# A change to a kernel

A Trainium2 kernel in Tile. Each change is traced through the code before it is run; then its result is given, and at the end why.

## The inputs

From the reference program:

~~~python
D_MODEL = 2048
BATCH = 1
SEQ = 256
DEPTH = 2
CHUNK = 64
RET_HEADS = 8
RET_HEAD_DIM = D_MODEL // 16
RET_WIDTH = RET_HEADS * RET_HEAD_DIM
LRU_WIDTH = D_MODEL // 2
LRU_GROUPS = 16
LRU_GROUP_DIM = LRU_WIDTH // LRU_GROUPS
CONV_W = 4
LRU_C = 8.0
MIX_WIDTH = RET_WIDTH + LRU_WIDTH
IN_WIDTH = 4 * RET_WIDTH + 2 * LRU_WIDTH
D_FF = ((8 * D_MODEL // 3 + 255) // 256) * 256
ROPE_BASE = 10000.0
EPS = 1e-6
kernel_name = "hybrid_retention_rglru_swiglu"
_drawn_inputs = setup_inputs
def setup_inputs(seed: int = 0) -> dict:
    key = jax.random.key(seed)
    ks = jax.random.split(key, 20)
    f32 = jnp.float32
    def nrm(k, shape, scale):
        return jax.random.normal(k, shape, f32) * scale
    def gain(k, shape):
        return 1.0 + 0.02 * jax.random.normal(k, shape, f32)
    u = jax.random.uniform(ks[13], (DEPTH, LRU_WIDTH), f32, 0.9, 0.999)
    a0 = u ** (1.0 / LRU_C)
    lam = jnp.log(a0) - jnp.log1p(-a0)
    return {
        "x": nrm(ks[0], (BATCH, SEQ, D_MODEL), 1.0),
        "norm1_g": gain(ks[1], (DEPTH, D_MODEL)),
        "w_in": nrm(ks[2], (DEPTH, D_MODEL, IN_WIDTH), D_MODEL ** -0.5),
        "ret_gn_g": gain(ks[3], (DEPTH, RET_WIDTH)),
        "lru_conv_w": nrm(ks[4], (DEPTH, CONV_W, LRU_WIDTH), CONV_W ** -0.5),
        "lru_conv_b": nrm(ks[5], (DEPTH, LRU_WIDTH), 0.01),
        "lru_wa": nrm(ks[6], (DEPTH, LRU_GROUPS, LRU_GROUP_DIM, LRU_GROUP_DIM), LRU_GROUP_DIM ** -0.5),
        "lru_ba": nrm(ks[7], (DEPTH, LRU_WIDTH), 0.01),
        "lru_wx": nrm(ks[8], (DEPTH, LRU_GROUPS, LRU_GROUP_DIM, LRU_GROUP_DIM), LRU_GROUP_DIM ** -0.5),
        "lru_bx": nrm(ks[9], (DEPTH, LRU_WIDTH), 0.01),
        "lru_lambda": lam,
        "lru_norm_g": gain(ks[10], (DEPTH, LRU_WIDTH)),
        "w_out": nrm(ks[11], (DEPTH, MIX_WIDTH, D_MODEL), MIX_WIDTH ** -0.5),
        "norm2_g": gain(ks[12], (DEPTH, D_MODEL)),
        "ffn_w_gate": nrm(ks[14], (DEPTH, D_MODEL, D_FF), D_MODEL ** -0.5),
        "ffn_w_up": nrm(ks[15], (DEPTH, D_MODEL, D_FF), D_MODEL ** -0.5),
        "ffn_w_down": nrm(ks[16], (DEPTH, D_FF, D_MODEL), D_FF ** -0.5),
        "final_g": gain(ks[17], (D_MODEL,)),
    }
def setup_inputs(seed=0):
    import zlib
    import numpy as np
    out = dict(_drawn_inputs(seed))
    spreads = {}
    factors = {'ret_gn_g': 5.821,
     'lru_ba': 21.531,
     'lru_bx': 8.0,
     'lru_norm_g': 3.199,
     'norm2_g': 3.268,
     'final_g': 7.986}
    for name, (base, spread) in spreads.items():
        noise = np.random.default_rng([zlib.crc32(name.encode()), seed]).standard_normal(out[name].shape)
        drawn = base * np.exp(spread * noise) if base else spread * noise
        out[name] = __import__('jax').numpy.asarray(drawn.astype(out[name].dtype))
    for name, factor in factors.items():
        out[name] = (out[name] * factor).astype(out[name].dtype)
    return out
~~~

## The kernel

This version passes the check below. Lines that stand in the diff are not repeated here, as marked.

~~~python
import math
from contextlib import ExitStack
import numpy as np
import concourse.bass as bass
import concourse.tile as tile
from concourse import mybir
from concourse._compat import with_exitstack
from concourse.masks import make_identity
F32 = mybir.dt.float32
F32R = mybir.dt.float32r
AF = mybir.ActivationFunctionType
ALU = mybir.AluOpType
P = 128
T = 256
D = 2048
DEPTH = 2
KD = D // P
NH = 8
DK = 128
NL = 8
DFF = 5632
# ... lines 22 to 28 stand in the diff
    ("g1", DEPTH * KD),
    ("g2", DEPTH * KD),
    ("gn", DEPTH * NH),
    ("cw", DEPTH * 4 * NL),
    ("cb", DEPTH * NL),
    ("ba", DEPTH * NL),
    ("bx", DEPTH * NL),
    ("lam", DEPTH * NL),
    ("ng", DEPTH * NL),
    ("gf", KD),
):
    PARAMS[_name] = (_at, _n)
    _at += _n
NPAR = _at
class Ticks:
    def __init__(self):
        self.now = 0
        self.waiting = {}
    def after(self, n, fn):
        self.waiting.setdefault(self.now + n, []).append(fn)
    def tick(self):
        self.now += 1
        for fn in self.waiting.pop(self.now, []):
            fn()
    def drain(self):
        while self.waiting:
            self.tick()
class Unit:
    def __init__(self, src, width, blocks, done=None, begin=None):
        self.src, self.width, self.blocks = src, width, blocks
        self.done, self.begin = done, begin
        self.split_at = (0, 2)
@with_exitstack
def trunk(ctx: ExitStack, tc, a, out):
# ... lines 63 to 69 stand in the diff
    one_p = pool("one", 1)
    two_p = pool("two", 2)
# ... lines 72 to 88 stand in the diff
    units = []
    st = {}
    def pair(x_ap, scale=None):
        t = op_p.tile([P, 2, T], F32R, tag="op", name="op")
        if scale is None:
            S.activation(out=t[:, 0, :], in_=x_ap, func=AF.Copy)
            V.tensor_tensor(out=t[:, 1, :], in0=x_ap, in1=t[:, 0, :].bitcast(F32), op=ALU.subtract)
        else:
            S.activation(out=t[:, 0, :], in_=x_ap, func=AF.Copy, scale=scale)
            V.scalar_tensor_tensor(
                out=t[:, 1, :], in0=x_ap, scalar=scale, in1=t[:, 0, :].bitcast(F32),
# ... lines 100 to 124 stand in the diff
        def block(i):
            ks = order[i : i + 4]
            def run():
                if i == 0:
# ... lines 129 to 153 stand in the diff
            G.dma_start(out=c["d"], in_=a["decay"][h])
# ... lines 155 to 180 stand in the diff
            G.tensor_tensor(out=ve, in0=ve, in1=mhalf, op=ALU.pow)
            c["mv"], c["rs"] = mv, ve
            tk.after(2, normed)
        def normed():
            on = one_p.tile([P, 2, DK], F32, tag="on", name="on")
            for j in range(2):
                V.tensor_scalar(
                    out=on[:, j, :], in0=c["o"][:, j * DK : (j + 1) * DK],
                    scalar1=c["mv"][:, j, 0:1], scalar2=c["rs"][:, j : j + 1],
# ... lines 190 to 210 stand in the diff
        def x_begin():
            c["w"] = one_p.tile([P, 2, P], F32, tag="gw", name="gw")
            G.dma_start(out=c["w"], in_=a["gates"][l, n])
            c["x"] = tmp("xb", T + 3)
# ... lines 215 to 221 stand in the diff
            for j in range(3):
                V.scalar_tensor_tensor(
# ... lines 224 to 310 stand in the diff
                            hold["ps"] = [big_ps.tile([P, 512], F32, tag="big", name="v_ps") for _ in range(2)]
                        w = slice(kk * 512, (kk + 1) * 512)
                        x2 = st["h1", k]
                        for j in range(2):
                            t = slice(j * P, (j + 1) * P)
                            ps = hold["ps"][j]
                            PE.matmul(ps, lhsT=x2[:, 0, t], rhs=u.hi[:, w], start=k == 0, stop=False)
# ... lines 318 to 361 stand in the diff
                    rest()
                    first_done()
                u.blocks.insert(3, held)
                u.split_at = (4, 4)
            res.append(u)
        for t, (f0, nf) in enumerate(THIRDS):
# ... lines 368 to 380 stand in the diff
            for n in range(KD):
                def done(ps, n=n, t=t):
                    residual(n, ps)
                    if t == len(THIRDS) - 1:
# ... lines 385 to 478 stand in the diff
    ang = (np.arange(T, dtype=f)[:, None] * inv[None, :]).astype(f)
    cos, sin = np.cos(ang).T.astype(f), np.sin(ang).T.astype(f)
    rot = np.stack([np.concatenate([cos, cos]), np.concatenate([sin, -sin])], axis=1)
    log_g = np.log1p(-np.exp2(-5.0 - np.arange(NH)))
    n = np.arange(T)
    d = np.exp(log_g[:, None, None] * np.abs(n[:, None] - n[None, :]))
    d = d * (n[:, None] // CHUNK <= n[None, :] // CHUNK) * DK ** -0.5
    decay = np.concatenate([d[:, 0:128, :], d[:, 128:256, 128:256]], axis=2)
    return np.ascontiguousarray(rot, dtype=f), np.ascontiguousarray(decay, dtype=f)
def _columns(w, k0=0, nk=None):
    L, K, N = w.shape
    w = w.reshape(L, K // P, P, N // P, P)[:, k0 : (k0 + nk if nk else None)]
    w = w.transpose(0, 3, 2, 1, 4)
    return np.ascontiguousarray(w).reshape(L, N // P, P, -1)
def _lay_out(i):
    i = {k: np.asarray(v) for k, v in i.items()}
    a = {}
    a["x"] = np.ascontiguousarray(i["x"][0].reshape(T, KD, P).transpose(2, 1, 0))
    w = i["w_in"]
    R = NH * DK
    a["w_in"] = _columns(np.concatenate([w[:, :, : 2 * R], w[:, :, 3 * R :]], axis=2))
    v = w[:, :, 2 * R : 3 * R].reshape(DEPTH, 4, 4, P, 2, 512)
    a["w_v"] = np.ascontiguousarray(v.transpose(0, 4, 1, 3, 2, 5)).reshape(DEPTH, 2, 4, P, 2048)
    a["w_out"] = _columns(i["w_out"])
    a["w_gate"] = _columns(i["ffn_w_gate"])
    a["w_up"] = _columns(i["ffn_w_up"])
    for t, (f0, nf) in enumerate(THIRDS):
        a[f"w_down{t}"] = _columns(i["ffn_w_down"], f0, nf)
    g = np.zeros((DEPTH, NL, P, 2, P), np.float32)
    for j, name in enumerate(("lru_wa", "lru_wx")):
        for s in range(2):
            e = slice(64 * s, 64 * s + 64)
            g[:, :, e, j, e] = i[name][:, s::2]
    a["gates"] = g
    cols = {
        "g1": i["norm1_g"], "g2": i["norm2_g"], "gn": i["ret_gn_g"], "cw": i["lru_conv_w"],
        "cb": i["lru_conv_b"], "ba": i["lru_ba"], "bx": i["lru_bx"], "lam": i["lru_lambda"],
        "ng": i["lru_norm_g"], "gf": i["final_g"],
    }
    a["par"] = np.ascontiguousarray(np.concatenate([cols[k].reshape(-1, P) for k in PARAMS]).T)
    a["rot"], a["decay"] = _tables()
    return a
def kernel(**inputs):
    import concourse.bacc as bacc
    from concourse.bass_utils import run_bass_kernel_spmd
    nc = bacc.Bacc("TRN2", target_bir_lowering=False, num_devices=1)
    arrays = {f"in_{k}_dram": v for k, v in _lay_out(inputs).items()}
    aps = {
        k[3:-5]: nc.dram_tensor(k, v.shape, mybir.dt.from_np(v.dtype), kind="ExternalInput").ap()
        for k, v in arrays.items()
    }
    out = nc.dram_tensor("out_dram", (P, KD, T), F32, kind="ExternalOutput").ap()
    with tile.TileContext(nc) as tc:
        trunk(tc, aps, out)
    r = run_bass_kernel_spmd(nc, [arrays], core_ids=[0])
    got = np.asarray(r.results[0]["out_dram"])
    return np.ascontiguousarray(got.transpose(2, 1, 0)).reshape(1, T, D)
~~~

## The check

Each version is built for the chip and then run in the instruction-level simulator with its race detector on. The run must end, and the outputs must be finite and agree with the reference within bounds. A version can fail by a data race, a semaphore race, a deadlock, NaN or inf, wrong values, a read of memory that it has not written, or a refusal by the build. The simulator fills memory that was never written with NaN and refuses most reads of bytes that still belong to an earlier tile. Tile gives a tile its slot at its first write; tiles of one tag take their slots in the order in which the code first writes them, while other ready work may be reordered; a deadlock over slots is found when the kernel is built.

## Change 1, to the kernel above

~~~diff
--- before.py
+++ after.py
@@ -22,7 +22,9 @@
 NF = DFF // P
 CHUNK = 64
 EPS = 1e-6
-THIRDS = [(0, 16), (16, 16), (32, 12)]
+THIRDS = [(0, 15), (15, 15), (30, 14)]
+RAW = 3
+GELU = math.sqrt(2.0 / math.pi)
 PARAMS = {}
 _at = 0
 for _name, _n in (
@@ -63,7 +65,7 @@
     nc = tc.nc
     pool = lambda name, bufs, **k: ctx.enter_context(tc.tile_pool(name=name, bufs=bufs, **k))
     const = pool("const", 1)
-    raw_p = pool("raw", 4)
+    raw_p = pool("raw", RAW)
     hi_p = pool("whi", 3)
     lo_p = pool("wlo", 3)
     op_p = pool("ops", 32)
@@ -72,17 +74,19 @@
     big_ps = pool("big", 4, space=bass.MemoryType.PSUM)
     sm_ps = pool("sm", 4, space=bass.MemoryType.PSUM)
     V, S, G, PE = nc.vector, nc.scalar, nc.gpsimd, nc.tensor
+    TWO = {"mix", "sg", "low", "z", "la", "lw", "lg"}
     def tmp(tag, n=T, dtype=F32):
-        pool = two_p if tag in ("mix", "sg") else one_p
-        return pool.tile([P, n], dtype, tag=tag, name=tag)
+        return (two_p if tag in TWO else one_p).tile([P, n], dtype, tag=tag, name=tag)
+    def small():
+        return sm_ps.tile([P, 512], F32, tag="sm", name="sm_ps")
     par = const.tile([P, NPAR], F32, name="par")
     rot = const.tile([P, 2, T], F32, name="rot")
     ones = const.tile([P, P], F32, name="ones")
     ident = const.tile([P, P], F32, name="ident")
-    eps = const.tile([P, 1], F32, name="eps")
     mhalf = const.tile([P, 2], F32, name="mhalf")
-    n8sp = const.tile([P, DEPTH * NL], F32, name="n8sp")
-    X = [const.tile([P, T], F32, name=f"x{k}") for k in range(KD)]
+    n4sp = const.tile([P, DEPTH * NL], F32, name="n4sp")
+    hb = const.tile([P, 2, DEPTH * NL], F32, name="hb")
+    X = const.tile([P, KD, T], F32, name="x")
     def col(name, i):
         return par[:, PARAMS[name][0] + i : PARAMS[name][0] + i + 1]
     tk = Ticks()
@@ -100,25 +104,41 @@
                 op0=ALU.mult, op1=ALU.subtract,
             )
         return t
-    def inv_rms(acc, n, key):
-        ps = sm_ps.tile([P, 512], F32, tag="sm", name="ssum")
-        PE.matmul(ps[:, :T], lhsT=ones, rhs=acc, start=True, stop=True)
+    def sums(parts, n, key):
+        ps = small()
+        for j in range(2):
+            for i, x in enumerate(parts):
+                PE.matmul(ps[:, j : j + 1], lhsT=x[:, j * P : (j + 1) * P], rhs=ones[:, 0:1],
+                          start=i == 0, stop=i == len(parts) - 1)
+        rc = two_p.tile([P, 2], F32, tag="rc", name="rc")
+        V.tensor_scalar(out=rc, in0=ps[:, 0:2], scalar1=1.0 / n, scalar2=EPS, op0=ALU.mult, op1=ALU.add)
+        G.tensor_tensor(out=rc, in0=rc, in1=mhalf, op=ALU.pow)
+        st[key + "c"] = rc
+    def spread(key):
+        dg = one_p.tile([P, 2, P], F32, tag="dg", name="dg")
+        ps = small()
+        for j in range(2):
+            V.tensor_scalar(out=dg[:, j, :], in0=ident, scalar1=st[key + "c"][:, j : j + 1], scalar2=None, op0=ALU.mult)
+        for j in range(2):
+            PE.matmul(ps[:, j * P : (j + 1) * P], lhsT=ones, rhs=dg[:, j, :], start=True, stop=True)
+        return ps[:, :T]
+    def rows(key):
         rs = two_p.tile([P, T], F32, tag="rs", name="rs")
-        S.activation(out=rs, in_=ps[:, :T], func=AF.Sqrt, scale=1.0 / n, bias=eps)
-        V.reciprocal(out=rs, in_=rs)
+        S.activation(out=rs, in_=spread(key), func=AF.Copy)
         st[key] = rs
     def accumulate(key, x_ap, first):
         if first:
-            st[key] = two_p.tile([P, T], F32, tag="acc", name="acc")
+            st[key] = one_p.tile([P, T], F32, tag="acc", name="acc")
             S.activation(out=st[key], in_=x_ap, func=AF.Square)
         else:
             sq = tmp("sq")
             S.activation(out=sq, in_=x_ap, func=AF.Square)
             V.tensor_tensor(out=st[key], in0=st[key], in1=sq, op=ALU.add)
-    def mm3(ps, whi, wlo, x2, start, stop):
-        PE.matmul(ps, lhsT=whi, rhs=x2[:, 0, :], start=start, stop=False)
-        PE.matmul(ps, lhsT=whi, rhs=x2[:, 1, :], start=False, stop=False)
-        PE.matmul(ps, lhsT=wlo, rhs=x2[:, 0, :], start=False, stop=stop)
+    def joined_halves(ps):
+        low, z = tmp("low"), tmp("z")
+        S.activation(out=low, in_=ps[:, T : 2 * T], func=AF.Copy)
+        V.tensor_tensor(out=z, in0=ps[:, 0:T], in1=low, op=ALU.add)
+        return z
     def column_unit(src, n_k, operand, done, begin=None, order=None):
         u = Unit(src, n_k * P, [], begin=begin)
         order = order or list(range(n_k))
@@ -129,25 +149,32 @@
                     u.ps = big_ps.tile([P, 512], F32, tag="big", name="acc_ps")
                 for k in ks:
                     w = slice(k * P, (k + 1) * P)
-                    mm3(u.ps[:, :T], u.hi[:, w], u.lo[:, w], operand(k), k == order[0], k == order[-1])
+                    x2 = operand(k)
+                    PE.matmul(u.ps, lhsT=u.hi[:, w], rhs=x2.rearrange("p a t -> p (a t)"),
+                              start=k == order[0], stop=False)
+                    PE.matmul(u.ps[:, T : 2 * T], lhsT=u.lo[:, w], rhs=x2[:, 0, :],
+                              start=False, stop=k == order[-1])
             return run
         u.blocks += [block(i) for i in range(0, n_k, 4)]
-        u.done = (lambda: done(u.ps[:, :T])) if done else None
+        u.done = lambda: done(u.ps)
         return u
     def rotary(ps, name):
+        z = joined_halves(ps)
         t, u, o = tmp("rt"), tmp("ru"), tmp(name)
         c, s = st["rot"][:, 0, :], st["rot"][:, 1, :]
-        V.tensor_tensor(out=t, in0=ps, in1=c, op=ALU.mult)
-        V.tensor_tensor(out=u[0:64], in0=ps[64:128], in1=s[64:128], op=ALU.mult)
-        V.tensor_tensor(out=u[64:128], in0=ps[0:64], in1=s[0:64], op=ALU.mult)
+        V.tensor_tensor(out=t, in0=z, in1=c, op=ALU.mult)
+        V.tensor_tensor(out=u[0:64], in0=z[64:128], in1=s[64:128], op=ALU.mult)
+        V.tensor_tensor(out=u[64:128], in0=z[0:64], in1=s[0:64], op=ALU.mult)
         V.tensor_tensor(out=o, in0=t, in1=u, op=ALU.add)
         return o
     def head(l, h):
         c = {}
         def g_done(ps):
+            z = joined_halves(ps)
+            V.tensor_tensor(out=z, in0=z, in1=st["rs"], op=ALU.mult)
             c["g"] = tmp("sg")
-            V.tensor_tensor(out=c["g"], in0=ps, in1=st["rs"], op=ALU.mult)
-            S.activation(out=c["g"], in_=c["g"], func=AF.Silu)
+            S.activation(out=c["g"], in_=z, func=AF.Tanh, scale=0.5)
+            V.scalar_tensor_tensor(out=c["g"], in0=c["g"], scalar=1.0, in1=z, op0=ALU.add, op1=ALU.mult)
             tk.after(1, turned)
         def q_done(ps):
             c["d"] = tmp("dec", 384)
@@ -155,26 +182,31 @@
             c["q"] = rotary(ps, "qT")
         def k_done(ps):
             c["k"] = rotary(ps, "kT")
-            tk.after(1, scores)
+            tk.after(3, scores)
         def scores():
-            ps = sm_ps.tile([P, 512], F32, tag="sm", name="sc_ps")
+            ps = small()
             PE.matmul(ps[:, 0:256], lhsT=c["k"][:, 0:128], rhs=c["q"], start=True, stop=True)
             PE.matmul(ps[:, 256:384], lhsT=c["k"][:, 128:256], rhs=c["q"][:, 128:256], start=True, stop=True)
+            c["s_ps"] = ps
+            tk.after(1, decayed)
+        def decayed():
             c["s"] = tmp("sT", 384)
-            V.tensor_tensor(out=c["s"], in0=ps[:, :384], in1=c["d"], op=ALU.mult)
+            V.tensor_tensor(out=c["s"], in0=c["s_ps"][:, :384], in1=c["d"], op=ALU.mult)
             tk.after(2, weighted)
         def weighted():
             v = st["v"]
             e = slice(h * DK, (h + 1) * DK)
-            ps = sm_ps.tile([P, 512], F32, tag="sm", name="o_ps")
+            ps = small()
             PE.matmul(ps[:, 0:128], lhsT=c["s"][:, 0:128], rhs=v[:, 0, e], start=True, stop=True)
             PE.matmul(ps[:, 128:256], lhsT=c["s"][:, 128:256], rhs=v[:, 0, e], start=True, stop=False)
             PE.matmul(ps[:, 128:256], lhsT=c["s"][:, 256:384], rhs=v[:, 1, e], start=False, stop=True)
             c["o"] = ps
+            tk.after(1, moments)
+        def moments():
             bn = two_p.tile([P, 2, 6], F32, tag="bn", name="bn")
             mv = two_p.tile([P, 2, 2], F32, tag="mv", name="mv")
             for j in range(2):
-                V.bn_stats(out=bn[:, j, :], in_=ps[:, j * DK : (j + 1) * DK])
+                V.bn_stats(out=bn[:, j, :], in_=c["o"][:, j * DK : (j + 1) * DK])
                 V.bn_aggr(out=mv[:, j, :], in_=bn[:, j, :])
             ve = two_p.tile([P, 2], F32, tag="ve", name="ve")
             G.tensor_scalar(out=ve, in0=mv[:, :, 1], scalar1=EPS, scalar2=None, op0=ALU.add)
@@ -190,21 +222,24 @@
                     op0=ALU.subtract, op1=ALU.mult,
                 )
             c["on"] = on
-            tk.after(1, turned)
+            tk.after(2, turned)
         def turned():
             if "g" not in c or "on" not in c or "turned" in c:
                 return
             c["turned"] = True
-            ps = sm_ps.tile([P, 512], F32, tag="sm", name="t_ps")
+            ps = small()
             for j in range(2):
                 PE.transpose(ps[:, j * P : (j + 1) * P], c["on"][:, j, :], ident)
+            c["t_ps"] = ps
+            tk.after(1, gated)
+        def gated():
             m = tmp("mix")
             V.scalar_tensor_tensor(
-                out=m, in0=ps[:, :T], scalar=col("gn", l * NH + h), in1=c["g"],
+                out=m, in0=c["t_ps"][:, :T], scalar=col("gn", l * NH + h), in1=c["g"],
                 op0=ALU.mult, op1=ALU.mult,
             )
-            st["mix", l, h] = pair(m)
-        return g_done, q_done, k_done
+            st["mix", l, h] = pair(m, 0.5)
+        return q_done, k_done, g_done
     def lru(l, n):
         c = {}
         i = l * NL + n
@@ -215,7 +250,8 @@
             G.memset(c["x"][:, 0:3], 0.0)
         def x_done(ps):
             x = c["x"]
-            V.tensor_tensor(out=x[:, 3 : T + 3], in0=ps, in1=st["rs"], op=ALU.mult)
+            z = joined_halves(ps)
+            V.tensor_tensor(out=x[:, 3 : T + 3], in0=z, in1=st["rs"], op=ALU.mult)
             xc = tmp("xc")
             w = lambda j: col("cw", (l * 4 + j) * NL + n)
             S.activation(out=xc, in_=x[:, 3 : T + 3], func=AF.Identity, scale=w(3), bias=col("cb", i))
@@ -224,87 +260,92 @@
                     out=xc, in0=x[:, j : j + T], scalar=w(j), in1=xc, op0=ALU.mult, op1=ALU.add
                 )
             c["xc"] = xc
-            tk.after(2, gates)
+            tk.after(4, gates)
         def gates():
-            ps = sm_ps.tile([P, 512], F32, tag="sm", name="g_ps")
+            ps = small()
             for j in range(2):
                 PE.matmul(ps[:, j * T : (j + 1) * T], lhsT=c["w"][:, j, :], rhs=c["xc"], start=True, stop=True)
-            r, g, at, sq = tmp("lr"), tmp("li"), tmp("la"), tmp("lq")
-            S.activation(out=r, in_=ps[:, 0:T], func=AF.Sigmoid, bias=col("ba", i))
-            S.activation(out=g, in_=ps[:, T : 2 * T], func=AF.Sigmoid, bias=col("bx", i))
-            S.activation(out=at, in_=r, func=AF.Exp, scale=n8sp[:, i : i + 1])
-            S.activation(out=r, in_=r, func=AF.Tanh, scale=n8sp[:, i : i + 1])
-            S.activation(out=sq, in_=at, func=AF.Square)
-            c.update(r=r, g=g, a=at, sq=sq)
+            c["g_ps"] = ps
+            tk.after(1, decays)
+        def decays():
+            r, g, at, tl, w = tmp("lr"), tmp("lg"), tmp("la"), tmp("lt"), tmp("lw")
+            n4 = n4sp[:, i : i + 1]
+            S.activation(out=r, in_=c["g_ps"][:, 0:T], func=AF.Tanh, scale=0.5, bias=hb[:, 0, i : i + 1])
+            S.activation(out=g, in_=c["g_ps"][:, T : 2 * T], func=AF.Tanh, scale=0.5, bias=hb[:, 1, i : i + 1])
+            S.activation(out=at, in_=r, func=AF.Exp, scale=n4, bias=n4)
+            S.activation(out=tl, in_=r, func=AF.Tanh, scale=n4, bias=n4)
+            S.activation(out=w, in_=at, func=AF.Square)
+            c.update(t=tl, g=g, a=at, w=w)
             tk.after(2, inputs)
         def inputs():
-            V.scalar_tensor_tensor(out=c["sq"], in0=c["sq"], scalar=1.0, in1=c["r"], op0=ALU.add, op1=ALU.mult)
-            S.activation(out=c["sq"], in_=c["sq"], func=AF.Sqrt, scale=-1.0)
-            V.tensor_tensor(out=c["g"], in0=c["g"], in1=c["xc"], op=ALU.mult)
-            tk.after(1, scan)
+            V.scalar_tensor_tensor(out=c["w"], in0=c["w"], scalar=1.0, in1=c["t"], op0=ALU.add, op1=ALU.mult)
+            V.scalar_tensor_tensor(out=c["g"], in0=c["g"], scalar=1.0, in1=c["xc"], op0=ALU.add, op1=ALU.mult)
+            st.setdefault(("lru", l, n // 2), []).append((c["w"], scan))
+            if n % 2:
+                tk.after(1, roots)
+        def roots():
+            for w, then in st["lru", l, n // 2]:
+                S.activation(out=w, in_=w, func=AF.Sqrt, scale=-0.25)
+            for w, then in st["lru", l, n // 2]:
+                tk.after(1, then)
         def scan():
-            V.tensor_tensor(out=c["g"], in0=c["g"], in1=c["sq"], op=ALU.mult)
-            V.tensor_tensor_scan(out=c["r"], data0=c["a"], data1=c["g"], initial=0.0, op0=ALU.mult, op1=ALU.add)
-            c["h"] = c["r"]
-            joined()
+            V.tensor_tensor(out=c["g"], in0=c["g"], in1=c["w"], op=ALU.mult)
+            h = tmp("lr")
+            V.tensor_tensor_scan(out=h, data0=c["a"], data1=c["g"], initial=0.0, op0=ALU.mult, op1=ALU.add)
+            y = st["y", l, n]
+            V.scalar_tensor_tensor(out=y, in0=h, scalar=0.5, in1=y, op0=ALU.mult, op1=ALU.mult)
+            accumulate(("ya", l), y, n == 0)
+            if n == NL - 1:
+                tk.after(2, lambda: sums([st["ya", l]], NL * P, "yr"))
+                tk.after(4, lambda: rows("yr"))
+                for k in range(NL):
+                    tk.after(6 + k, lambda k=k: scaled(k))
         def y_done(ps):
-            y = one_p.tile([P, T], F32, tag=f"y{n}", name="y")
-            V.tensor_tensor(out=y, in0=ps, in1=st["rs"], op=ALU.mult)
-            S.activation(out=y, in_=y, func=AF.Gelu_apprx_tanh)
-            c["y"] = y
-            tk.after(1, joined)
-        def joined():
-            if "h" not in c or "y" not in c or "joined" in c:
-                return
-            c["joined"] = True
-            y = c["y"]
-            V.tensor_tensor(out=y, in0=c["h"], in1=y, op=ALU.mult)
-            accumulate(("ya", l), y, n == 0)
+            z = joined_halves(ps)
+            y = one_p.tile([P, T], F32, tag=f"gy{n}", name="y")
             st["y", l, n] = y
-            if n == NL - 1:
-                tk.after(2, lambda: inv_rms(st["ya", l], NL * P, ("yr", l)))
-                for k in range(NL):
-                    tk.after(4 + k, lambda k=k: scaled(k))
+            V.tensor_tensor(out=y, in0=z, in1=st["rs"], op=ALU.mult)
+            c["y2"] = tmp("y2")
+            S.activation(out=c["y2"], in_=y, func=AF.Square)
+            tk.after(1, cubic)
+        def cubic():
+            y2 = c["y2"]
+            V.tensor_scalar(out=y2, in0=y2, scalar1=0.044715, scalar2=1.0, op0=ALU.mult, op1=ALU.add)
+            V.tensor_tensor(out=y2, in0=y2, in1=st["y", l, n], op=ALU.mult)
+            S.activation(out=y2, in_=y2, func=AF.Tanh, scale=GELU)
+            tk.after(1, gelu)
+        def gelu():
+            y = st["y", l, n]
+            V.scalar_tensor_tensor(out=y, in0=c["y2"], scalar=1.0, in1=y, op0=ALU.add, op1=ALU.mult)
         def scaled(k):
             m = tmp("mix")
             V.scalar_tensor_tensor(
-                out=m, in0=st["y", l, k], scalar=col("ng", l * NL + k), in1=st["yr", l],
+                out=m, in0=st["y", l, k], scalar=col("ng", l * NL + k), in1=st["yr"],
                 op0=ALU.mult, op1=ALU.mult,
             )
             st["mix", l, NH + k] = pair(m)
         return x_begin, x_done, y_done
+    def residual(k, ps):
+        V.tensor_tensor(out=X[:, k, :], in0=ps[:, T : 2 * T], in1=X[:, k, :], op=ALU.add)
+        V.tensor_tensor(out=X[:, k, :], in0=ps[:, 0:T], in1=X[:, k, :], op=ALU.add)
     def after_residual(k, nxt, gains):
-        if nxt is not None:
-            st[nxt, k] = pair(X[k], gains(k))
-            accumulate("xa", X[k], k == 0)
-            if k == KD - 1:
-                tk.after(2, lambda: inv_rms(st["xa"], D, "rs"))
-        else:
-            accumulate("xa", X[k], k == 0)
-            S.activation(out=X[k], in_=X[k], func=AF.Copy, scale=gains(k))
-    def residual(k, ps):
-        V.tensor_tensor(out=X[k], in0=ps, in1=X[k], op=ALU.add)
-    def layer_head(l):
-        def rotation():
-            r = one_p.tile([P, 2, T], F32, tag="rotl", name="rotl")
-            for j in range(2):
-                V.tensor_tensor(out=r[:, j, :], in0=rot[:, j, :], in1=st["rs"], op=ALU.mult)
-            st["rot"] = r
-            ps = sm_ps.tile([P, 512], F32, tag="sm", name="rc_ps")
-            for j in range(2):
-                PE.matmul(ps[:, j : j + 1], lhsT=st["rs"][0:1, j * P : (j + 1) * P], rhs=ones[0:1, 0:1], start=True, stop=True)
-            rc = two_p.tile([P, 2], F32, tag="rc", name="rc")
-            V.tensor_copy(out=rc, in_=ps[:, 0:2])
-            st["rc"] = rc
-            st["v"] = one_p.tile([P, 2, NH * DK], F32, tag="v", name="v")
-        return rotation
+        accumulate("xa", X[:, k, :], k == 0)
+        st[nxt, k] = pair(X[:, k, :], gains(k))
+        if k == KD - 1:
+            tk.after(2, lambda: sums([st["xa"]], D, "rs"))
+            tk.after(4, lambda: rows("rs"))
+    def rotation():
+        r = one_p.tile([P, 2, T], F32, tag="rotl", name="rotl")
+        for j in range(2):
+            V.tensor_tensor(out=r[:, j, :], in0=rot[:, j, :], in1=st["rs"], op=ALU.mult)
+        st["rot"] = r
     def v_units(l):
         res = []
         for g in range(2):
             hold = {}
             for s in range(4):
                 u = Unit(a["w_v"][l, g, s], 2048, [])
-                def block(kk, u=u, s=s, hold=hold, g=g):
+                def block(kk, u=u, s=s, hold=hold):
                     def run():
                         k = s * 4 + kk
                         if k == 0:
@@ -318,44 +359,43 @@
                             PE.matmul(ps, lhsT=x2[:, 0, t], rhs=u.lo[:, w], start=False, stop=False)
                             PE.matmul(ps, lhsT=x2[:, 1, t], rhs=u.hi[:, w], start=False, stop=k == KD - 1)
                     return run
+                def evacuate(hold=hold, g=g):
+                    if g == 0:
+                        st["v"] = one_p.tile([P, 2, NH * DK], F32, tag="v", name="v")
+                    for j in range(2):
+                        S.activation(
+                            out=st["v"][:, j, g * 512 : (g + 1) * 512], in_=hold["ps"][j],
+                            func=AF.Copy, scale=st["rsc"][:, j : j + 1],
+                        )
                 u.blocks = [block(kk) for kk in range(4)]
                 if s == 3:
-                    def done(hold=hold, g=g):
-                        for j in range(2):
-                            S.activation(
-                                out=st["v"][:, j, g * 512 : (g + 1) * 512], in_=hold["ps"][j],
-                                func=AF.Copy, scale=st["rc"][:, j : j + 1],
-                            )
-                    u.done = done
+                    u.done = lambda f=evacuate, g=g: tk.after(8, f) if g == 0 else f()
                 res.append(u)
         return res
+    REC_AFTER = [2, 3, 2, 3, 2, 3, 2]
     def layer_units(l):
         res = v_units(l)
-        rotation = layer_head(l)
-        res[0].begin = lambda: tk.after(5, rotation)
+        res[0].begin = lambda: tk.after(22, rotation)
         proj = lambda n, done, begin=None: column_unit(
             a["w_in"][l, n], KD, lambda k: st["h1", k], done, begin)
-        heads, rec = [], []
+        heads = []
         for h in range(NH):
-            g_done, q_done, k_done = head(l, h)
+            q_done, k_done, g_done = head(l, h)
             heads += [proj(h, q_done), proj(8 + h, k_done), proj(16 + h, g_done)]
+        heads[-4], heads[-3], heads[-2] = heads[-3], heads[-2], heads[-4]
         for n in range(NL):
             x_begin, x_done, y_done = lru(l, n)
-            rec.append([proj(24 + n, x_done, x_begin), proj(32 + n, y_done)])
-        for n in range(NL):
-            res += rec[n] + [heads.pop(0)]
-        res += heads
-        order = list(range(8, 16)) + list(range(8))
+            res += [proj(24 + n, x_done, x_begin), proj(32 + n, y_done)]
+            for _ in range(REC_AFTER[n] if n < NL - 1 else len(heads)):
+                res.append(heads.pop(0))
+        order = [0, 1, 2, 3, 4, 5, 6] + list(range(8, 16)) + [7]
         for n in range(KD):
             def done(ps, n=n):
                 residual(n, ps)
                 after_residual(n, "h2", lambda k: col("g2", l * KD + k))
-            u = column_unit(
-                a["w_out"][l, n], KD, lambda k: st["mix", l, k], done,
-                order=order,
-            )
+            u = column_unit(a["w_out"][l, n], KD, lambda k: st["mix", l, k], done, order=order)
             if n == 0:
-                first, rest, first_done = u, u.blocks.pop(), u.done
+                rest, first_done = u.blocks.pop(), u.done
                 u.done = None
             if n == 1:
                 def held(rest=rest, first_done=first_done):
@@ -368,13 +408,15 @@
             for f in range(f0, f0 + nf):
                 c = {}
                 def gate(ps, c=c):
+                    z = joined_halves(ps)
                     c["g"] = tmp("sg")
-                    V.tensor_tensor(out=c["g"], in0=ps, in1=st["rs"], op=ALU.mult)
-                    S.activation(out=c["g"], in_=c["g"], func=AF.Silu)
+                    V.tensor_tensor(out=z, in0=z, in1=st["rs"], op=ALU.mult)
+                    S.activation(out=c["g"], in_=z, func=AF.Silu)
                 def up(ps, c=c, f=f):
+                    z = joined_halves(ps)
                     m = tmp("mix")
-                    V.tensor_tensor(out=m, in0=ps, in1=st["rs"], op=ALU.mult)
-                    V.tensor_tensor(out=m, in0=m, in1=c["g"], op=ALU.mult)
+                    V.tensor_tensor(out=c["g"], in0=c["g"], in1=st["rs"], op=ALU.mult)
+                    V.tensor_tensor(out=m, in0=z, in1=c["g"], op=ALU.mult)
                     st["act", f] = pair(m)
                 res.append(column_unit(a["w_gate"][l, f], KD, lambda k: st["h2", k], gate))
                 res.append(column_unit(a["w_up"][l, f], KD, lambda k: st["h2", k], up))
@@ -385,94 +427,114 @@
                         if l + 1 < DEPTH:
                             after_residual(n, "h1", lambda k: col("g1", (l + 1) * KD + k))
                         else:
-                            after_residual(n, None, lambda k: col("gf", k))
+                            last(n)
                 res.append(column_unit(a[f"w_down{t}"][l, n], nf, lambda k, f0=f0: st["act", f0 + k], done))
         return res
+    def last(k):
+        if k < KD - 1:
+            accumulate("xa", X[:, k, :], k == 0)
+        else:
+            st["sq"] = tmp("sq")
+            V.tensor_tensor(out=st["sq"], in0=X[:, k, :], in1=X[:, k, :], op=ALU.mult)
+        S.activation(out=X[:, k, :], in_=X[:, k, :], func=AF.Copy, scale=col("gf", k))
     for l in range(DEPTH):
         units += layer_units(l)
-    AHEAD, SPLIT = 4, 2
     def load(n):
         if n < len(units):
             u = units[n]
             u.raw = raw_p.tile([P, 2048], F32, tag="raw", name="raw")
-            nc.sync.dma_start(out=u.raw[:, : u.width], in_=u.src)
-    def split(n, part):
+            for q in range(4 if n == 0 else 1):
+                w = slice(q * 512, (q + 1) * 512) if n == 0 else slice(0, u.width)
+                if n == 0:
+                    nc.sync.dma_start(out=X[:, q, :], in_=a["x"][:, q])
+                nc.sync.dma_start(out=u.raw[:, w], in_=u.src[:, w])
+    def split(n, part, parts=2):
         if n >= len(units):
             return
         u = units[n]
         if part == 0:
             u.hi = hi_p.tile([P, 2048], F32R, tag="whi", name="whi")
             u.lo = lo_p.tile([P, 2048], F32R, tag="wlo", name="wlo")
-        w = slice(part * u.width // 2, (part + 1) * u.width // 2)
+        w = slice(part * u.width // parts, (part + 1) * u.width // parts)
         S.activation(out=u.hi[:, w], in_=u.raw[:, w], func=AF.Copy)
         V.tensor_tensor(out=u.lo[:, w], in0=u.raw[:, w], in1=u.hi[:, w].bitcast(F32), op=ALU.subtract)
+        if part == parts - 1:
+            load(n + RAW)
+    i0, nl = PARAMS["lam"]
+    sp = [const.tile([P, nl], F32, name=f"sp{j}") for j in range(4)]
+    def softplus():
+        lam = par[:, i0 : i0 + nl]
+        V.tensor_scalar(out=sp[0], in0=lam, scalar1=-1.0, scalar2=None, op0=ALU.mult)
+        V.tensor_tensor(out=sp[1], in0=sp[0], in1=lam, op=ALU.max)
+        S.activation(out=sp[1], in_=sp[1], func=AF.Exp, scale=-1.0)
+        V.tensor_scalar(out=sp[2], in0=sp[1], scalar1=2.0, scalar2=None, op0=ALU.add)
+        V.reciprocal(out=sp[2], in_=sp[2])
+        V.tensor_tensor(out=sp[1], in0=sp[1], in1=sp[2], op=ALU.mult)
+        V.tensor_tensor(out=sp[2], in0=sp[1], in1=sp[1], op=ALU.mult)
+        V.memset(sp[3], 1.0 / 17.0)
+        for j in range(15, 0, -2):
+            V.tensor_tensor(out=sp[3], in0=sp[3], in1=sp[2], op=ALU.mult)
+            V.tensor_scalar(out=sp[3], in0=sp[3], scalar1=1.0 / j, scalar2=None, op0=ALU.add)
+        V.tensor_tensor(out=sp[3], in0=sp[3], in1=sp[1], op=ALU.mult)
+        V.tensor_scalar(out=sp[0], in0=sp[0], scalar1=0.0, scalar2=None, op0=ALU.max)
+        V.scalar_tensor_tensor(out=sp[3], in0=sp[3], scalar=2.0, in1=sp[0], op0=ALU.mult, op1=ALU.add)
+        V.tensor_scalar(out=n4sp, in0=sp[3], scalar1=-4.0, scalar2=None, op0=ALU.mult)
+        for j, name in enumerate(("ba", "bx")):
+            b0 = PARAMS[name][0]
+            V.tensor_scalar(out=hb[:, j, :], in0=par[:, b0 : b0 + nl], scalar1=0.5, scalar2=None, op0=ALU.mult)
     with tc.manual_schedule():
-        G.dma_start(out=par, in_=a["par"])
-        nc.sync.dma_start(out=X[0], in_=a["x"][:, 0])
+        S.dma_start(out=par, in_=a["par"])
         load(0)
-        for k in range(1, KD):
-            S.dma_start(out=X[k], in_=a["x"][:, k])
-        G.dma_start(out=rot, in_=a["rot"])
-        for n in range(1, AHEAD):
-            load(n)
+        for n in range(1, 4):
+            nc.sync.dma_start(out=X[:, 4 * n : 4 * n + 4, :], in_=a["x"][:, 4 * n : 4 * n + 4])
+            if n < RAW:
+                load(n)
+        S.dma_start(out=rot, in_=a["rot"])
         V.memset(ones, 1.0)
-        V.memset(eps, EPS)
         V.memset(mhalf, -0.5)
         make_identity(nc, ident)
-        i0, n = PARAMS["lam"]
-        lam = par[:, i0 : i0 + n]
-        sp = [const.tile([P, n], F32, name=f"sp{j}") for j in range(4)]
-        def softplus():
-            V.tensor_scalar(out=sp[0], in0=lam, scalar1=-1.0, scalar2=None, op0=ALU.mult)
-            V.tensor_tensor(out=sp[1], in0=sp[0], in1=lam, op=ALU.max)
-            S.activation(out=sp[1], in_=sp[1], func=AF.Exp, scale=-1.0)
-            V.tensor_scalar(out=sp[2], in0=sp[1], scalar1=2.0, scalar2=None, op0=ALU.add)
-            V.reciprocal(out=sp[2], in_=sp[2])
-            V.tensor_tensor(out=sp[1], in0=sp[1], in1=sp[2], op=ALU.mult)
-            V.tensor_tensor(out=sp[2], in0=sp[1], in1=sp[1], op=ALU.mult)
-            V.memset(sp[3], 1.0 / 17.0)
-            for j in range(15, 0, -2):
-                V.tensor_tensor(out=sp[3], in0=sp[3], in1=sp[2], op=ALU.mult)
-                V.tensor_scalar(out=sp[3], in0=sp[3], scalar1=1.0 / j, scalar2=None, op0=ALU.add)
-            V.tensor_tensor(out=sp[3], in0=sp[3], in1=sp[1], op=ALU.mult)
-            V.tensor_scalar(out=sp[0], in0=sp[0], scalar1=0.0, scalar2=None, op0=ALU.max)
-            V.scalar_tensor_tensor(out=sp[3], in0=sp[3], scalar=2.0, in1=sp[0], op0=ALU.mult, op1=ALU.add)
-            V.tensor_scalar(out=n8sp, in0=sp[3], scalar1=-8.0, scalar2=None, op0=ALU.mult)
-        split(0, 0)
-        for k in range(KD):
-            st["h1", k] = pair(X[k], col("g1", k))
-            if k == 3:
-                split(0, 1)
-            if k == 9:
-                split(1, 0)
-        split(1, 1)
-        xa = two_p.tile([P, T], F32, tag="acc", name="acc")
-        G.tensor_tensor(out=xa, in0=X[0], in1=X[0], op=ALU.mult)
+        def operands(n, q):
+            split(n, q, 4)
+            k = 4 * n + q
+            st["h1", k] = pair(X[:, k, :], col("g1", k))
+        for q in range(4):
+            operands(0, q)
+        xa = one_p.tile([P, T], F32, tag="acc", name="acc")
+        G.tensor_tensor(out=xa, in0=X[:, 0, :], in1=X[:, 0, :], op=ALU.mult)
         for k in range(1, KD):
             sq = tmp("sq")
-            G.tensor_tensor(out=sq, in0=X[k], in1=X[k], op=ALU.mult)
+            G.tensor_tensor(out=sq, in0=X[:, k, :], in1=X[:, k, :], op=ALU.mult)
             G.tensor_tensor(out=xa, in0=xa, in1=sq, op=ALU.add)
-        tk.after(12, lambda: inv_rms(xa, D, "rs"))
-        tk.after(13, layer_head(0))
-        tk.after(14, softplus)
-        units[0].begin = None
+        tk.after(19, lambda: sums([xa], D, "rs"))
+        tk.after(21, lambda: rows("rs"))
+        tk.after(27, softplus)
         for n, u in enumerate(units):
-            load(n + AHEAD)
             if u.begin:
                 u.begin()
             for b, block in enumerate(u.blocks):
-                for part in range(2):
-                    if b == u.split_at[part]:
-                        split(n + SPLIT, part)
+                if n < 3:
+                    operands(n + 1, b)
+                else:
+                    for part in range(2):
+                        if b == u.split_at[part]:
+                            if n == 3:
+                                split(4, part)
+                            split(n + 2, part)
                 block()
                 tk.tick()
             if u.done:
                 u.done()
         tk.drain()
-        inv_rms(st["xa"], D, "rs")
+        sums([st["xa"], st["sq"]], D, "rs")
+        ps = spread("rs")
+        rs = two_p.tile([P, T], F32, tag="rs", name="rs")
+        S.activation(out=rs, in_=ps, func=AF.Copy)
         for k in range(KD):
-            (G if k % 4 == 3 else V).tensor_tensor(out=X[k], in0=X[k], in1=st["rs"], op=ALU.mult)
-            (nc.sync if k % 2 == 0 else S).dma_start(out=out[:, k], in_=X[k])
+            if k % 4 == 3:
+                G.tensor_tensor(out=X[:, k, :], in0=X[:, k, :], in1=rs, op=ALU.mult)
+            else:
+                V.tensor_tensor(out=X[:, k, :], in0=X[:, k, :], in1=ps, op=ALU.mult)
+            (nc.sync if k % 2 == 0 else S).dma_start(out=out[:, k], in_=X[:, k, :])
 def _tables():
     f = np.float32
     inv = (f(1.0) / (f(10000.0) ** (np.arange(0, DK, 2, dtype=f) / f(DK)))).astype(f)
~~~

### Trace

**Step 1. Hunks.**
- `THIRDS` becomes 15/15/14, `RAW = 3`, `GELU` is added.
- Raw pool goes from 4 to 3 slots. Tags `low`, `z`, `la`, `lw`, `lg` join `two_p`. `n4sp` and `hb` replace `n8sp`, and `eps` goes. X becomes one tile.
- `inv_rms` becomes `sums`, `spread`, `rows`. `acc` drops to one slot.
- Column units fill a whole 512-column bank, and `joined_halves` adds the halves.
- `head` now returns q, k, g, with later ticks. The LRU gets tanh gates and paired roots, and the gelu is spelled out.
- V evacuation is delayed. The `w_out` order and held block change.
- `load`/`split` are chained. The start-up and final norm are rewritten.

**Step 2. SBUF space.** Is there room? In bytes per partition, padded to 32:
- const: par 240·4 = 960, rot 2048, ones 512, ident 512, mhalf 32, n4sp 64, hb 128, X 16384, sp 4·64 = 256. Sum 20896.
- raw, hi, lo: 9·8192 = 73728. ops: 32·2048 = 65536.
- one: dec and sT 3072; thirteen tags of 1024 (qT, kT, rt, ru, on, gw, xc, lr, lt, sq, acc, y2, dg) 13312; xb 1056; gy 8192; rotl 2048; v 8192. Sum 35872.
- two: seven tags 14336, rs 2048, rc/bn/mv/ve 320. Sum 16704.

The total is 212736. The Trainium skill's SBUF page gives about 208 KiB usable, about 212,800 bytes. It fits with about 100 bytes spare; a hidden builder allocation above that would break it, and none is printed. PSUM has 4 + 4 banks.

**Step 3. Wide matmul.** The first matmul writes 512 fp32 columns, exactly one bank, with `start`. The `lo` one adds at `T:2T` with `start=False`. Is any bit cleared or stale? The opening matmul covers both halves, so 0:T holds hi·xhi and T:2T holds hi·xlo + lo·xhi. The matmul with `stop` writes only the second half; the skill's PSUM page says last_mm has no observable effect on hardware. `joined_halves` gives V one PSUM input and one SBUF input. In rotary both SBUF inputs now start at 64, or both at 0, so the quadrants match.

**Step 4. Norms.** `sums` gives out[t, j], summing over partitions, with `rhs=ones[:,0:1]`. In the final call the two parts close column 0 before column 1's start clears bits, so no open group is hurt. `spread` multiplies ones by diag(rc), broadcasting rc over partitions; `dg` is fully written. For k=15, `last` squares X before the gain is applied, and `st["sq"]` is the last `sq` tile. Correct.

**Step 5. Start-up loads.** load(0) issues four X slices and four raw quarters, then X 4–15, load(1) and load(2). operands(0,3) ends split(0) and issues load(3). Units 0, 1, 2 split 1, 2, 3 and issue loads 4, 5, 6. Unit 3 splits 4 and 5 and issues 7 and 8; unit 4 splits 6 and issues 9. Each load follows both readers of the slot it takes. At unit 3, hi 3, 4, 5 are live, and hi 2's matmuls are already issued. h1 k=4..7 is made during unit 0 and used by unit 1; k=12..15 is made in unit 2 and used in unit 3.

**Step 6. First ticks.** sums runs at 19, rows at 21, rotation at 22, evacuation of g=0 at 16+8 = 24, softplus at 27. Evacuation needs `st["rsc"]`, set at 19. x0 ends at 36, so `rs` exists; `n4sp` and `hb` are read at 41. g=0 and g=1 hold 2+2 big banks; evacuation at 24 and g=1's at 32 precede the next allocation. In layer 1, rows at +4 precedes rotation at +22. In the FFN, rows runs in tick 4, just before the first gate's done.

**Step 7. Heads.** After k: scores +3, decayed +4, weighted +6, moments +7, normed +9, turned +11, gated +12. Popping 2,3,2,3,2,3,2 leaves g5,q6,k6,q7,k7,g6,g7. Does `on` (one slot) of head 7 overtake head 6? With k6 at 0, on6 is written at 9, g6 ends at 12 and turned(6) runs at 13. on7 is written at 8+9 = 17, so it follows the reader. `dec` for head 7 is issued after tick 4, where decayed(6) already ran. qT is read at 3, before q7 at 4. For head 0, g0 ends at k0+12 and k1 at k0+20, also in order. `small` holds at most about three banks.

**Step 8. LRU.** With x_n done at 0: gates 4, decays 5, inputs 7, roots 8, scan 9 for odd n. y finishes at 4, cubic 5, gelu 6, before scan. An even n waits with its la, lw, lg in the second slots; the next even decays comes well after both scans. `lr` is reused by h only after decays has read r. Algebra: x = −4sp(t+1) = log a; −0.25(a²+1)tanh(x) = (1−a²)/4. The halved root times 2·sig·xc is right, and 0.5·h·(1+tanh)y is gelu(y)·h. Silu's doubled value meets `pair(m, 0.5)`.

**Step 9. w_out.** With y7 at Y, scan runs at Y+5 and scaled at Y+11..Y+18, while the heads run to Y+28. Mix 7 appears at k7+12. The held block runs after tick k7+14, so the key exists. Mix 6 comes at k7+6, used after +9. Splitting for `w_out` unit 3 sits at b=4, after held at b=3, so hi of unit 0 is free. The single `acc` slot was released by the `yr` sums long before `xa` restarts.

**Step 10. Operand slots.** h1 16 + mix 16 = 32. h2 takes slots of dead h1. FFN holds 16+15 = 31; in the last third 14 act + 16 new h1 = 30. Widths 1920 and 1792 still make four blocks. The `rs` tag has at most two live tiles, rs and yr.

**Step 11. Ending.** S copies `ps` to `rs`, and V reads the same bank; Tile orders same-bank accesses. G reads only SBUF `rs`, as required for an engine without PSUM access.

**Step 12. Weighing.** No fault was found. The narrowest places are the roughly 100 bytes of SBUF left and the half-bank `stop`. The riskiest new access is held's read of mix 7, closed by `tk.after(1, gated)` landing at tick k7+12 before the block after k7+14. The forecast is a pass.

Verdict before the run: it passes the check (chance of passing: 82 in 100).

### Result

The version passed the check.

## Why change 1 passed

A near version deadlocked:

~~~text
DeadlockException: Deadlock detected!
Tile y2_1233 (needed by I-1234, InstActivation from kernel.py::309) is waiting for a slot of tag 'y2' (without tag= or offset=, a tile's tag is its name) of pool 'one' (bufs=1); all of that tag's slots are held by y_1231.
Tile raw_1275 (needed by I-1276, InstDMACopy from kernel.py::450) is waiting for a slot of tag 'raw' (without tag= or offset=, a tile's tag is its name) of pool 'raw' (bufs=3); all of that tag's slots are held by raw_1081, raw_1137, raw_1197.
If the tiles on a line above must be live at the same time, raise bufs= for their tag or give some of them another tag.
  line 593, in kernel: with tile.TileContext(nc) as tc:
~~~

From that version to this one:

~~~diff
--- before.py
+++ after.py
@@ -303,5 +303,5 @@
         def y_done(ps):
             z = joined_halves(ps)
-            y = one_p.tile([P, T], F32, tag=f"y{n}", name="y")
+            y = one_p.tile([P, T], F32, tag=f"gy{n}", name="y")
             st["y", l, n] = y
             V.tensor_tensor(out=y, in0=z, in1=st["rs"], op=ALU.mult)
~~~

The easiest place to break is in `y_done`, where two tiles of `one_p` (bufs=1) are alive together. One is the long-lived `y`, read until `scaled`. The other is the scratch `c["y2"] = tmp("y2")`, whose tag is "y2". With `tag=f"gy{n}"` the eight long-lived tags are gy0 to gy7, and none equals "y2".

The near version used `tag=f"y{n}"`. At n=2 that string is also "y2", so `y` and the scratch shared one slot. The message states this: `y2_1233`, needed by I-1234, an InstActivation, waits for tag 'y2', held by `y_1231`.

That activation is the Square reading `y`. The slot is freed only after later readers of `y`, among them `gelu`, which itself needs `c["y2"]`. So the slot holder waits for the tile that waits for the slot. The rule comes from the message: tiles of one tag in one pool share its bufs.

The raw line, with `raw_1275` waiting behind three held raw tiles, is likely a consequence: the code before it in order is stuck, so the splits that free raw slots do not run. The build found the near version's cycle, so no program existed for a chip.

The trace in hindsight. The forecast was right, but no step asked the deciding question. Step 2 comes nearest: it counts "gy 8192" apart from `y2`, which is how the tags stand, yet it never tests whether a generated tag can equal a fixed one. Step 8 places cubic and gelu in time without saying which slots `y` and the scratch hold. Step 12 names the read of mix 7 as riskiest; the near version shows a tag clash was at least as close.

One tick count is false, in steps 9 and 12. The space total recounts to 212736 bytes, and the result settles that it fits. Mix 7 appears at k7+10, not k7+12: g7 ends at k7+8, so its `tk.after(1, turned)` fires in tick k7+9 right after `normed` has set `on`, and `gated` follows one tick later. The held block does run after tick k7+14, so the key exists all the same and the conclusion stands. In step 7, "at most about three banks" is an estimate, not a count. It rests on no printed sum.

To carry over. When a change adds a scratch tag to a one-slot pool that also has tags built from a loop index, expand the generated names and compare them with every fixed tag, then check whether tiles sharing a tag must be alive together.
